# A change to a kernel

A Trainium2 kernel in raw Bass. Each change is traced through the code before it is run; then its result is given, and at the end why.

## The inputs

From the reference program:

~~~python
D_MODEL = 1024
BATCH = 1
SEQ = 1024
DEPTH = 2
N_META = 16
BLOCK = 128
PAD = BLOCK - N_META
WINDOW = 128
ROPE_THETA = 10000.0
HEAD_DIM = 64
A_HEADS = 4
A_KV_HEADS = 2
A_WIDTH = A_HEADS * HEAD_DIM
B_HEADS = 4
B_QK_DIM = HEAD_DIM
B_V_DIM = 2 * HEAD_DIM
B_WIDTH = B_HEADS * B_V_DIM
C_HEADS = 4
C_DK = HEAD_DIM
C_DV = HEAD_DIM
C_WIDTH = C_HEADS * C_DV
C_CHUNK = 16
D_MIX = A_WIDTH + B_WIDTH + C_WIDTH
IN_SPLITS = (A_WIDTH, A_KV_HEADS * HEAD_DIM, A_KV_HEADS * HEAD_DIM, A_WIDTH,
             2 * B_HEADS * B_QK_DIM, 2 * B_HEADS * B_QK_DIM, B_WIDTH, B_WIDTH,
             C_HEADS * C_DK, C_WIDTH, C_HEADS * C_DK, C_HEADS * C_DK, C_WIDTH)
N_IN = sum(IN_SPLITS)
ALPHA = (2 * DEPTH) ** 0.25
BETA = (8 * DEPTH) ** -0.25
LN_EPS = 1e-5
RMS_EPS = 1e-6
NEG = -1e30
F_MIN = 1e-30
kernel_name = "hymba_style_bidir_hybrid_block"
_drawn_inputs = setup_inputs
def setup_inputs(seed: int = 0) -> dict:
    key = jax.random.key(seed)
    ks = jax.random.split(key, 14)
    nrm = jax.random.normal
    return {
        "x": nrm(ks[0], (BATCH, SEQ, D_MODEL), jnp.float32),
        "meta": nrm(ks[1], (N_META, D_MODEL), jnp.float32),
        "emb_ln_g": 1.0 + 0.02 * nrm(ks[2], (D_MODEL,), jnp.float32),
        "emb_ln_b": 0.02 * nrm(ks[3], (D_MODEL,), jnp.float32),
        "w_in": nrm(ks[4], (DEPTH, D_MODEL, N_IN), jnp.float32) * D_MODEL ** -0.5,
        "w_out": nrm(ks[5], (DEPTH, D_MIX, D_MODEL), jnp.float32) * (D_MIX ** -0.5) * BETA,
        "a_sink": 0.5 * nrm(ks[6], (DEPTH, A_HEADS), jnp.float32),
        "b_lam": 0.1 * nrm(ks[7], (DEPTH, 4, B_QK_DIM), jnp.float32),
        "b_subln_w": 1.0 + 0.02 * nrm(ks[8], (DEPTH, B_WIDTH), jnp.float32),
        "c_lb_logits": 0.5 * nrm(ks[9], (DEPTH, C_HEADS * C_DK), jnp.float32),
        "c_norm_w": 1.0 + 0.02 * nrm(ks[10], (DEPTH, C_WIDTH), jnp.float32),
        "ln_g": 1.0 + 0.02 * nrm(ks[11], (DEPTH, D_MODEL), jnp.float32),
        "ln_b": 0.02 * nrm(ks[12], (DEPTH, D_MODEL), jnp.float32),
    }
def setup_inputs(seed=0):
    import zlib
    import numpy as np
    out = dict(_drawn_inputs(seed))
    spreads = {}
    factors = {'meta': 3.306,
     'a_sink': 64.0,
     'b_subln_w': 23.769,
     'c_lb_logits': 6.551,
     'c_norm_w': 25.026}
    for name, (base, spread) in spreads.items():
        noise = np.random.default_rng([zlib.crc32(name.encode()), seed]).standard_normal(out[name].shape)
        drawn = base * np.exp(spread * noise) if base else spread * noise
        out[name] = __import__('jax').numpy.asarray(drawn.astype(out[name].dtype))
    for name, factor in factors.items():
        out[name] = (out[name] * factor).astype(out[name].dtype)
    return out
~~~

## The kernel

This version passes the check below. Parts that the changes do not touch are left out, as marked.

~~~python
from contextlib import ExitStack
import numpy as np
import concourse.bass as bass
from concourse import mybir
ALU = mybir.AluOpType
ACT = mybir.ActivationFunctionType
F32 = mybir.dt.float32
F32R = mybir.dt.float32r
I32 = mybir.dt.int32
AX = mybir.AxisListType
P = 128
DM = 1024
DEPTH = 2
META = 16
HD = 64
REAL = 8
TILES = REAL + 1
MT = REAL
TOK = REAL * P + META
KT = DM // P
CW = 256
SCALE = HD ** -0.5
ALPHA = (2 * DEPTH) ** 0.25
LN_EPS, RMS_EPS, F_MIN, E_MAX, NEG = 1e-5, 1e-6, 1e-30, 1e37, -1e30
G_MAX = 1e19
LAM_INIT = [0.8 - 0.6 * float(np.exp(-0.3 * l)) for l in range(DEPTH)]
QA, KA, VA, GA, QB, KB, VB, GB, QC, IC, ZF, ZB, GC = (
    0, 256, 384, 512, 768, 1280, 1792, 2304, 2816, 3072, 3328, 3584, 3840)
LEVELS = 8
HALF = [0] + [2 ** (i - 1) for i in range(1, LEVELS)]
SPAN = [(0, 4 * P), (4 * P, TOK)]
def span(half, h):
    a, b = SPAN[half]
    return (a, b) if h <= META // 2 else (a, min(b, REAL * P))
SEG_N = [TOK if h <= META else REAL * P for h in (1, 2, 4, 8, 16, 32, 64, 128)]
SEG_LEN = [n // h for n, h in zip(SEG_N, (1, 2, 4, 8, 16, 32, 64, 128))]
SEG_AT = [sum(SEG_LEN[:i]) for i in range(8)]
SEG_ALL = sum(SEG_LEN)
GROUPS = ["C0", "C1", "A", "B0", "B1", "B2", "B3"]
Y_COL = {"A": 0, "B0": 256, "B1": 384, "B2": 512, "B3": 640, "C0": 768, "C1": 896}
Y_WIDTH = {g: 256 if g == "A" else 128 for g in GROUPS}
Y_SLOTS = 4
Y_LAG = 3
I_LAG = 2
H_LAG = 4
def rows(t):
    return META if t == MT else P
def q_tiles(l):
    return TILES if l < DEPTH - 1 else REAL
def cols(t):
    return slice(t * P, t * P + rows(t))
def numbered(keys):
    return {k: i + 1 for i, k in enumerate(keys)}
def chunks_of(group):
    if group[0] == "C":
        o = P * int(group[1])
        return [("qf", "T", [(QC + o, P), (ZF + o, P)]), ("b", "T", [(ZB + o, P)]),
                ("vg", "N", [(IC + o, P), (GC + o, P)])]
    if group == "A":
        return [("q", "N", [(QA, CW)]), ("kv", "N", [(KA, CW)]), ("g", "N", [(GA, CW)])]
    if group[0] == "B":
        o = P * int(group[1])
        return [("qk", "N", [(QB + o, P), (KB + o, P)]), ("vg", "N", [(VB + o, P), (GB + o, P)])]
    return [(c, "N", [(c * CW, CW)]) for c in range(DM // CW)]
CHUNKS = [(l, g, *c) for l in range(DEPTH) for g in [*GROUPS, "O"] for c in chunks_of(g)]
CHUNK = {(l, g, name): i for i, (l, g, name, _, _) in enumerate(CHUNKS)}
CHUNK_DMAS = np.cumsum([len(c[4]) for c in CHUNKS]).tolist()
T_PIECES = [(0, 348), (348, 346), (694, 346)]
S_PIECES = [(0, 348), (348, 348), (696, 344)]
S_W = 348
PHASES = ["I"] + [(l, g) for l in range(DEPTH) for g in [*GROUPS, "O"]]
PHASE = {k: i for i, k in enumerate(PHASES)}
def window(t):
    if t == MT:
        return 0, 1
    return max(t - 1, 0), min(t + 1, REAL - 1) - max(t - 1, 0) + 1
def units(l, g, name):
    if g[0] == "C" and name != "vg":
        return [(f, j) for f in range(2 if name == "qf" else 1) for j in range(3)]
    if g == "O" or (g == "A" and name in ("q", "g")):
        return list(range(q_tiles(l)))
    return list(range(TILES))
def level_fills(half, lev):
    a = 4 * half
    out = [(a, 2), (a + 2, 2)]
    if half and HALF[lev] <= META // 2:
        out.append((MT, 1))
    return out
def level_steps():
    steps = [(lev, half) for lev in range(LEVELS) for half in range(2)]
    return [(lev, half, i if i < TILES else None) for i, (lev, half) in enumerate(steps)]
def b_passes(l):
    heads = [None] + [g for g in GROUPS if g[0] == "B"] + [None]
    return list(zip(heads, heads[1:]))
def b_steps(l, g, nx):
    made = [(c, x) for c in ("qk", "vg") for x in units(l, nx, c)] if nx else []
    made = [made[i:i + 2] for i in range(0, len(made), 2)]
    n = q_tiles(l) if g else 0
    steps = max(n, len(made) + 1 if made else 0)
    made = made + [[]] * (steps - len(made))
    return [(t if t < n else None, made[t], made[t - 1] if t else []) for t in range(steps)]
def b_step(l, g, t, k):
    steps = [(h, u) for h in GROUPS if h[0] == "B" for u in range(q_tiles(l))]
    i = steps.index((g, t)) + k
    return steps[i] if 0 <= i < len(steps) else None
def heads_of(made, j):
    return made[j][1] if j < len(made) and made[j][0] == "qk" else None
def bank_plan():
    used, plan = [0] * 8, {}
    def add(key, bank):
        plan[key] = (bank, used[bank])
        used[bank] += 1
    def transposed(what, l, tiles, beside_scores=False):
        for t in tiles:
            for j in range(2):
                add((what, l, t, j), j if beside_scores else 2 + 2 * (t % 2) + j)
# ... lines 117 to 175 left out
BANK = bank_plan()
HT = [("h", 0, TILES)] + [x for l in range(DEPTH) for x in
                          [("y", l, q_tiles(l))] + ([("h", l + 1, TILES)] if l < DEPTH - 1 else [])]
T_SPLIT = numbered([(w, l, t, j) for w, l, n in HT for t in range(n) for j in range(2)])
NORM = numbered([("I", t) for t in range(TILES)] + [(l, t) for l in range(DEPTH) for t in range(q_tiles(l))])
HEADS_IN = [(l, g, x, t) for l in range(DEPTH) for g in GROUPS if g[0] != "C"
            for x in (("q", "kv") if g == "A" else ("qk",)) for t in units(l, g, x)]
ROPE = numbered(HEADS_IN)
QK_HI = numbered(HEADS_IN)
Y_OUT = numbered([(l, g, t) for l in range(DEPTH) for g in GROUPS for t in range(q_tiles(l))])
LEVEL = numbered([(l, g, lev, half) for l in range(DEPTH) for g in GROUPS if g[0] == "C"
                  for lev in range(LEVELS) for half in range(2)])
SEG = numbered([(l, g, lev, half) for l in range(DEPTH) for g in GROUPS if g[0] == "C"
                for lev in range(LEVELS + 1) for half in range(2)])
C_PAIR = numbered([(l, g) for l in range(DEPTH) for g in GROUPS if g[0] == "C"])
RSTD = numbered([("I", t) for t in range(TILES)] + [x for l in range(DEPTH) for x in
                [(l, g, t) for g in GROUPS if g != "A" for t in range(q_tiles(l))]
                + [(l, t) for t in range(q_tiles(l))]])
A_HEAD = numbered([(l, t, h) for l in range(DEPTH) for t in range(q_tiles(l)) for h in range(4)])
B_COMP = numbered([(l, g, t, c) for l in range(DEPTH) for g in GROUPS if g[0] == "B"
                   for t in range(q_tiles(l)) for c in range(2)])
B_STEP = numbered([(l, g, t) for l in range(DEPTH) for g in GROUPS if g[0] == "B" for t in range(q_tiles(l))])
A_PV = numbered([(l, t, h) for l in range(DEPTH) for t in range(q_tiles(l)) for h in range(3)])
GATE = numbered([(l, g, t) for l in range(DEPTH) for g in GROUPS
# ... lines 200 to 223 left out
BAND_W = 400 + 272 + 144
CONSTS = shape_constants()
def band_columns(t):
    if t == MT:
        return slice(672, 816)
    if t == REAL - 1:
        return slice(400, 672)
    return slice(P, 400) if t == 0 else slice(0, 400)
def build(nc, x, meta, emb_ln_g, emb_ln_b, w_in, w_out, a_sink, b_lam, c_lb_logits, norm_cols,
          ln_g, ln_b, eye, rope_cos, rope_sin, pair_mask, band_mask, out):
    top = ExitStack()
    def sb(stack, name, shape, dt=F32):
        return stack.enter_context(nc.sbuf_tensor(name, shape, dt))
    def sem(name):
        return top.enter_context(nc.semaphore(name))
    h_dram = nc.dram_tensor("h_dram", (TILES, P, DM), F32, kind="Internal").ap()
    y_dram = nc.dram_tensor("y_dram", (TILES, P, DM), F32, kind="Internal").ap()
# ... lines 241 to 251 left out
    y_stage = sb(top, "y_stage", [P, Y_SLOTS, 256])
# ... lines 253 to 281 left out
    KF_, QB_, QF_, KB_ = range(4)
    qk = sb(sc, "qk", [P, 4, TOK])
    q_c = sb(sc, "q_c", [P, TOK])
    seg = sb(sc, "seg", [P, 2, SEG_ALL])
    k_pair = sb(sc, "k_pair", [P, 2, TOK])
# ... lines 287 to 297 left out
    v_a = sb(sa, "v_a", [P, TILES, P])
# ... lines 299 to 303 left out
    pT_a = sb(sa, "pT_a", [P, 2, 4, P])
# ... lines 305 to 322 left out
    psum = top.enter_context(nc.psum_tensor("psum", [P, 8, 512], F32))
# ... lines 324 to 364 left out
    block = top.enter_context(nc.Block())
    def view(t, p0, np_, off, dims):
        full = t[:]
        width = full.ap[0][0]
        return bass.AP(tensor=full.tensor, offset=p0 * width + off, ap=[[width, np_], *dims])
    def h_rows(h, j, t):
        return h[:, 0:KT * TOK].rearrange("p (k c) -> p k c", k=KT)[:, 4 * j:4 * j + 4, cols(t)]
    def slot_of(g):
        return (int(g[1]) + 1) % 2
    def bank(key):
        return BANK[key][0]
    def wait_free(eng, key):
        b, n = BANK[key]
        if n:
            eng.wait_ge(released[b], n)
    def wait_filled(eng, key):
        b, n = BANK[key]
        eng.wait_ge(filled[b], n + 1)
    def wait_read(eng, key):
        b, n = BANK[key]
        eng.wait_ge(released[b], n + 1)
    def phase_start(eng, key):
        before = PHASES[PHASE[key] - 1]
        if before == "I":
            wait_read(eng, ("h", 0, TILES - 1, 1))
        elif before[1] == "O":
            wait_read(eng, ("h", before[0] + 1, TILES - 1, 1))
        else:
            wait_y(eng, *before, q_tiles(before[0]) - 1)
    def wait_y(eng, l, g, t):
        if g[0] == "B":
            eng.wait_ge(b_y, B_STEP[l, g, t])
        else:
            wait_read(eng, ("o", l, g, t))
    def level_ap(lev, side, p0, np_, a, n):
        h = HALF[lev]
        left, right = (KF_, KB_) if side == "k" else (QB_, QF_)
        return view(qk, p0, np_, left * TOK + a, [[2 * h, n // (2 * h)], [(right - left) * TOK + h, 2], [1, h]])
    def k_sum():
        return state[:, 0].rearrange("p t c -> p (t c)")[:, 0:TOK]
    @block.sync
    def _(sp):
        def load_ln(g_ap, b_ap):
            sp.dma_start(ln_w[:, 0], g_ap.partition_broadcast(P)).then_inc(ln_in, 16)
            sp.dma_start(ln_w[:, 1], b_ap.partition_broadcast(P)).then_inc(ln_in, 16)
        for t in range(REAL):
            sp.dma_start(hbuf[:, t], x[0, t * P:(t + 1) * P, :]).then_inc(rows_in[t], 16)
            if t == 0:
                sp.dma_start(ident[:], eye).then_inc(ident_in, 16)
                load_ln(emb_ln_g, emb_ln_b)
        sp.dma_start(hbuf[0:META, MT], meta).then_inc(rows_in[MT], 16)
        def load_chunk(i):
            l, g, name, kind, parts = CHUNKS[i]
            if i:
                sp.wait_ge(w_split, i)
            w = (w_out if g == "O" else w_in)[l].rearrange("(k p) n -> p k n", p=P)
            at = 0
            for c0, n in parts:
                sp.dma_start(w_raw[:, :, at:at + n], w[:, :, c0:c0 + n]).then_inc(w_loaded, 16)
                at += n
        def save_h(l, n):
            for t in range(n):
                sp.wait_ge(h_ready, NORM["I" if l < 0 else l, t])
                if l == DEPTH - 1:
                    sp.dma_start(out[0, t * P:(t + 1) * P, :], hbuf[:, t]).then_inc(out_saved, 16)
                else:
                    sp.dma_start(h_dram[t, 0:rows(t)], hbuf[0:rows(t), t]).then_inc(h_saved, 16)
# ... lines 432 to 445 left out
        for l in range(DEPTH):
            if l:
                phase_start(sp, (l - 1, "O"))
            for g in GROUPS:
# ... lines 450 to 452 left out
                for t in range(q_tiles(l)):
# ... lines 454 to 456 left out
                    sp.dma_start(y_dram[t, 0:rows(t), c:c + Y_WIDTH[g]],
                                 y_stage[0:rows(t), n % Y_SLOTS, 0:Y_WIDTH[g]]).then_inc(y_saved[n % Y_SLOTS], 16)
                    if g == GROUPS[-1]:
                        for s in range(Y_SLOTS):
# ... lines 461 to 474 left out
    def _(pool):
# ... lines 476 to 492 left out
        def add_ln_bias(l, tiles):
            for t in tiles:
                pool.wait_ge(scaled, NORM[l, t])
                row = hbuf[0:rows(t), t, :]
                pool.tensor_tensor(row, row, ln_w[0:rows(t), 1, :], ALU.add).then_inc(h_ready, 1)
# ... lines 498 to 500 left out
        for i, (l, g, name, _, _) in enumerate(CHUNKS):
            if i + 1 < len(CHUNKS):
                split_chunk(i + 1)
            if g == "O" and name == DM // CW - 1:
                add_ln_bias(l, range(q_tiles(l)))
    @block.tensor
    def _(pe):
        def split_product(out_ap, lhs, rhs, ks=range(KT)):
            for k in ks:
                for a, b in ((0, 0), (1, 0), (0, 1)):
                    last = nc.tensor.matmul(out_ap, lhs[a](k), rhs[b](k), start=k == 0 and a + b == 0,
                                            stop=k == KT - 1 and b == 1)
            return last
        def half_unit(l, g, name, x, h):
            key = ("unit", l, g, name, x)
            i, b = CHUNK[l, g, name], bank(key)
            if h == 0:
                pe.wait_ge(w_split, i + 1)
                wait_free(pe, key)
            last = split_product(psum[:, b, 0:CW],
                                 [lambda k, h=h: h[:, k * TOK + x * P:k * TOK + (x + 1) * P] for h in (hT_hi, hT_lo)],
                                 [lambda k, w=w: w[:, i % 2, k, 0:CW] for w in (w_hi, w_lo)],
                                 range(h * KT // 2, (h + 1) * KT // 2))
            if h == 1:
                last.then_inc(filled[b], 1)
        def project(l, g, name, kind, only=None):
            heads = g != "O" and name in HEAD_T
            last_chunk = g == "O" and name == DM // CW - 1 and l < DEPTH - 1
            if heads and g == "A":
                phase_start(pe, (l, g))
            i = CHUNK[l, g, name]
            pe.wait_ge(w_split, i + 1)
            for x in units(l, g, name) if only is None else [only]:
                key = ("unit", l, g, name, x)
                b = bank(key)
                if g == "O" and name == 0:
                    for j in range(2):
                        wait_read(pe, ("y", l, x, j))
                wait_free(pe, key)
                if kind == "T":
                    f, (a, n) = x[0], T_PIECES[x[1]]
                    last = split_product(
                        psum[:, b, 0:n],
                        [lambda k, w=w: w[:, i % 2, k, f * P:(f + 1) * P] for w in (w_hi, w_lo)],
                        [lambda k, h=h: h[:, k * TOK + a:k * TOK + a + n] for h in (hT_hi, hT_lo)])
                else:
                    last = split_product(
                        psum[:, b, 0:CW],
                        [lambda k, h=h: h[:, k * TOK + x * P:k * TOK + (x + 1) * P] for h in (hT_hi, hT_lo)],
                        [lambda k, w=w: w[:, i % 2, k, 0:CW] for w in (w_hi, w_lo)])
                last.then_inc(filled[b], 1)
                if heads and x:
                    transposes_of(l, g, name, x - 1)
                if last_chunk and x >= H_LAG - 1:
                    transpose_h(l, x - H_LAG + 1)
            if heads:
                transposes_of(l, g, name, units(l, g, name)[-1])
            if last_chunk:
                for t in range(TILES - H_LAG + 1, TILES):
                    transpose_h(l, t)
        def transpose_h(l, t):
            pe.wait_ge(h_ready, NORM[l, t])
            transpose_rows("h", l + 1, t, hbuf[:, t])
        def transpose_y(l, t):
            pe.wait_ge(y_in[t % 2], 16 * (sum((q_tiles(m) + 1 - t % 2) // 2 for m in range(l)) + t // 2 + 1))
            transpose_rows("y", l, t, y_load[:, t % 2])
        def transpose_rows(what, l, t, src):
            for j in range(2):
                key = (what, l, t, j)
                b = bank(key)
                wait_free(pe, key)
                for k in range(4):
                    c = (4 * j + k) * P
                    last = nc.tensor.transpose(psum[:, b, k * P:k * P + rows(t)], src[0:rows(t), c:c + P],
                                               ident[0:rows(t), 0:rows(t)])
                last.then_inc(filled[b], 1)
        def mix_c(l, g):
            phase_start(pe, (l, g))
            for lev, half, vg_tile in level_steps():
                h = HALF[lev]
                pe.wait_ge(level_selected, LEVEL[l, g, lev, half])
                pe.wait_ge(seg_ready, SEG[l, g, lev, half])
                for first, n in level_fills(half, lev):
                    key = ("level", l, g, lev, first)
                    b = bank(key)
                    wait_free(pe, key)
                    for j in range(n):
                        a, m = (first + j) * P, rows(first)
                        q_ap = q_c[:, a:a + m] if lev == 0 else level_ap(lev, "q", 0, P, a, m)
                        for hh in range(2):
                            at = (2 * j + hh) * m
                            o_ap = psum[0:m, b, at:at + m]
                            if lev:
                                o_ap = o_ap.rearrange("p (n s h) -> p n s h", s=2, h=h)
                            last = nc.tensor.matmul(o_ap, k_pair[:, hh, a:a + m], q_ap, start=True, stop=True)
                    last.then_inc(filled[b], 1)
                if vg_tile is not None:
                    project(l, g, "vg", "N", vg_tile)
            for half in range(2):
                pe.wait_ge(seg_ready, SEG[l, g, LEVELS, half])
            def k_transposes(t):
                key = ("knat", l, g, t)
                wait_free(pe, key)
                for d, slot in enumerate((KF_, KB_)):
                    last = nc.tensor.transpose(psum[0:rows(t), bank(key), d * P:(d + 1) * P],
                                               qk[:, slot, cols(t)], ident[:])
                last.then_inc(filled[bank(key)], 1)
            order = [MT, *range(REAL)]
            k_transposes(order[0])
            for i, t in enumerate(order):
                if i + 1 < TILES:
                    k_transposes(order[i + 1])
                key = ("u", l, g, t)
                wait_free(pe, key)
                wait_read(pe, ("knat", l, g, t))
                wait_read(pe, ("unit", l, g, "vg", t))
                for d in range(2):
                    last = nc.tensor.matmul(psum[:, bank(key), d * P:(d + 1) * P], k_nat[0:rows(t), i % 2, d, :],
                                            v_c[0:rows(t), t, :], start=True, stop=True)
                last.then_inc(filled[bank(key)], 1)
            pe.wait_ge(state_ready, C_PAIR[l, g])
            pe.wait_ge(scores_c_ready, C_PAIR[l, g])
            for t in range(q_tiles(l)):
                key = ("o", l, g, t)
                b, m = bank(key), rows(t)
                wait_free(pe, key)
                first = True
                for d, slot in enumerate((QF_, QB_)):
                    if t == (MT, REAL - 1)[d]:
                        continue
                    nc.tensor.matmul(psum[0:m, b, 0:P], qk[:, slot, cols(t)], state[:, d, t, :],
                                     start=first, stop=False)
                    first = False
                for hh in range(2):
                    s_ap = pc_meta[:, hh, :] if t == MT else pc[:, t, hh, :]
                    last = nc.tensor.matmul(psum[0:m, b, hh * HD:(hh + 1) * HD], s_ap,
                                            v_c[0:m, t, hh * HD:(hh + 1) * HD], start=False, stop=hh == 1)
                last.then_inc(filled[b], 1)
        def stacked(out_ap, q_ap, kh_ap, kl_ap):
            nc.tensor.matmul(out_ap, q_ap, kh_ap, start=True, stop=False)
            return nc.tensor.matmul(out_ap, q_ap, kl_ap, start=False, stop=True)
        def transposes_of(l, g, x, t):
            key, n, src = HEAD_T[x](l, g, t)
            pe.wait_ge(roped, ROPE[l, g, x, t])
            wait_free(pe, key)
            for j in range(n):
                last = nc.tensor.transpose(psum[:, bank(key), j * P:(j + 1) * P],
                                           src[:, t % 2, j].rearrange("p d c -> p (d c)"), ident[:])
            last.then_inc(filled[bank(key)], 1)
        HEAD_T = {"q": lambda l, g, t: (("qT", l, g, t), 4, twice_a),
                  "kv": lambda l, g, t: (("kT", l, g, t), 2, twice_a),
                  "qk": lambda l, g, t: (("qkT", l, g, t), 4, twice_b)}
        def mix_a(l):
# ... lines 654 to 658 left out
            def scores(t, h):
# ... lines 660 to 665 left out
                wait_free(pe, key)
                q_ap = qkT_a[:, h, cols(t)]
                stacked(psum[0:m, b, 0:n * P], q_ap, qkT_a[:, 4 + h // 2, f * P:(f + n) * P],
                        klT_a[:, h // 2, f * P:(f + n) * P])
                last = stacked(psum[0:m, b, n * P:n * P + META], q_ap, qkT_a[:, 4 + h // 2, cols(MT)],
                               klT_a[:, h // 2, cols(MT)])
                last.then_inc(filled[b], 1)
            def attend(t):
                f, n = window(t)
                m = rows(t)
                o_key = ("o", l, g, t)
                def p_transposes(h):
                    key = ("pT", l, g, t, h)
                    b = bank(key)
                    pe.wait_ge(a_exp, A_HEAD[l, t, h])
                    wait_free(pe, key)
                    for j in range(n):
                        nc.tensor.transpose(psum[:, b, j * P:j * P + m], s_a[0:m, t % 2, h, j * P:(j + 1) * P],
                                            ident[0:m, 0:m])
                    last = nc.tensor.transpose(psum[0:META, b, n * P:n * P + m],
                                               s_a[0:m, t % 2, h, n * P:n * P + META], ident[0:m, 0:m])
                    last.then_inc(filled[b], 1)
                p_transposes(0)
                project(l, g, "g", "N", t)
                for h in range(4):
                    if h < 3:
                        p_transposes(h + 1)
                    scores(t + 1, h)
                    wait_read(pe, ("pT", l, g, t, h))
                    if h == 0:
                        wait_free(pe, o_key)
                    for j in range(n + 1):
                        kr = P if j < n else META
                        last = nc.tensor.matmul(psum[0:m, bank(o_key), h * P:(h + 1) * P],
                                                pT_a[0:kr, h % 2, j, 0:m], v_a[0:kr, f + j if j < n else MT, :],
                                                start=j == 0, stop=j == n)
                    last.then_inc(a_pv if h < 3 else filled[bank(o_key)], 1)
            for h in range(4):
                scores(0, h)
            for t in range(q_tiles(l)):
                attend(t)
        def pass_b(l, g, nx):
            def scores(step, c):
                if step is None:
                    return
                g, t = step
                sl = slot_of(g)
                if t == 0:
                    wait_read(pe, ("qkT", l, g, TILES - 1))
                m = rows(t)
                key = ("s", l, g, t, c)
                b = bank(key)
                wait_free(pe, key)
                for i, (a, n) in enumerate(S_PIECES):
                    last = stacked(psum[0:m, b + i, 0:n], qkT_b[:, sl, c, cols(t)], qkT_b[:, sl, 2 + c, a:a + n],
                                   klT_b[:, sl, c, a:a + n])
                last.then_inc(filled[b], 1)
            def transposes(t, j):
                m = rows(t)
                key = ("aT", l, g, t, j)
                b = bank(key)
                wait_free(pe, key)
                for i in range(3):
                    k = 3 * j + i
                    last = nc.tensor.transpose(psum[:, b, i * P:i * P + m], p0_b[0:m, B_STEP[l, g, t] % 2, k * P:(k + 1) * P],
                                               ident[0:m, 0:m])
                last.then_inc(filled[b], 1)
            def values(t):
                m = rows(t)
                key = ("o", l, g, t)
                if t == 0:
                    wait_read(pe, ("unit", l, g, "vg", TILES - 1))
                wait_free(pe, key)
                for k in range(TILES):
                    if k % 3 == 0:
                        wait_read(pe, ("aT", l, g, t, k // 3))
                    last = nc.tensor.matmul(psum[0:m, 0, 0:P], aT_b[:, k, 0:m], v_b[:, slot_of(g), k, :],
                                            start=k == 0, stop=k == TILES - 1)
                last.then_inc(filled[0], 1)
# ... lines 745 to 793 left out
    def _(act):
        n_sca = [0]
        def then(ins):
            n_sca[0] += 1
            ins.then_inc(sca, 1)
            act.wait_ge(sca, n_sca[0])
        def hi_of_rows(what, l, t):
            for j in range(2):
                key = (what, l, t, j)
                wait_filled(act, key)
                nc.scalar.copy(h_rows(hT_hi, j, t),
                               psum[:, bank(key), :].rearrange("p (k c) -> p k c", k=4)[:, :, 0:rows(t)]).then_inc(hi_split, 1)
        def rstd_of(l, t):
            m = rows(t)
            act.wait_ge(var_ready, NORM[l, t])
            then(nc.scalar.activation(rstd[0:m, t, 0:1], mean_var[0:m, t, 1:2], ACT.Ln, bias=eps_ln[0:m]))
            then(nc.scalar.activation(rstd[0:m, t, 0:1], rstd[0:m, t, 0:1], ACT.Exp, scale=-0.5))
            then(nc.scalar.activation(rstd[0:m, t, 1:2], mean_var[0:m, t, 0:1], ACT.Copy, scale=rstd[0:m, t, 0:1]))
            then(nc.scalar.activation(rstd[0:m, t, 1:2], rstd[0:m, t, 1:2], ACT.Copy, scale=-1.0))
            nc.scalar.activation(hbuf[0:m, t, :], hbuf[0:m, t, :], ACT.Identity, scale=rstd[0:m, t, 0:1],
                                 bias=rstd[0:m, t, 1:2]).then_inc(rstd_ready, 1)
# ... lines 815 to 823 left out
        def evac_c(l, g):
            for name in ("qf", "b"):
                for f, j in units(l, g, name):
# ... lines 827 to 831 left out
                    if name == "qf" and f == 0:
                        nc.scalar.copy(q_c[:, a:a + n], src)
                        slot = QB_
                    else:
                        slot = KF_ if name == "qf" else KB_
                    nc.scalar.activation(qk[:, slot, a:a + n], src, ACT.Exp, scale=-1.0).then_inc(released[b], 1)
        def mix_c(l, g):
            for i, (lev, half, vg_tile) in enumerate(level_steps()):
# ... lines 840 to 842 left out
                a, e = span(half, HALF[lev])
                for hh in range(2):
                    p0 = hh * HD
                    src = k_sum()[p0:p0 + HD, a:e] if lev == 0 else level_ap(lev, "k", p0, HD, a, e - a)
                    dst = k_pair[p0:p0 + HD, hh, a:e]
                    if lev:
                        dst = dst.rearrange("p (n s h) -> p n s h", s=2, h=HALF[lev])
                    ins = nc.scalar.copy(dst, src)
                ins.then_inc(level_selected, 1)
                x = level_steps()[i - 1][2] if i else None
                if x is not None:
# ... lines 854 to 857 left out
                    nc.scalar.activation(ge_c[:, x, :], psum[:, bank(key), P:2 * P], ACT.Exp, scale=-1.0)\
                        .then_inc(released[bank(key)], 1)
            for i, t in enumerate([MT, *range(REAL)]):
                key = ("knat", l, g, t)
                wait_filled(act, key)
                if i >= 2:
                    wait_filled(act, ("u", l, g, [MT, *range(REAL)][i - 2]))
                m = rows(t)
                nc.scalar.copy(k_nat[0:m, i % 2], psum[0:m, bank(key), 0:2 * P].rearrange("p (d c) -> p d c", d=2))\
                    .then_inc(released[bank(key)], 1)
            sigmoid_of((l, g, None), ge_c[:])
            for t in range(q_tiles(l)):
                key = ("o", l, g, t)
                wait_filled(act, key)
                m = rows(t)
                for hh in range(2):
                    then(nc.scalar.activation(k_nat[0:m, 0, 0, hh * HD:(hh + 1) * HD],
                                              psum[0:m, bank(key), hh * HD:(hh + 1) * HD], ACT.Square,
                                              accum_out=sumsq[0:m, t, hh:hh + 1]))
                then(nc.scalar.activation(rstd[0:m, t, :], sumsq[0:m, t, :], ACT.Ln, bias=eps_rms[0:m], scale=1.0 / HD))
                nc.scalar.activation(rstd[0:m, t, :], rstd[0:m, t, :], ACT.Exp, scale=-0.5).then_inc(rstd_ready, 1)
        def sigmoid_of(key, ge):
            act.wait_ge(gate_den, GATE[key])
            then(nc.scalar.activation(ge, ge, ACT.Ln))
            nc.scalar.activation(ge, ge, ACT.Exp, scale=-1.0).then_inc(gate_sig, 1)
        def evac_n(l, g, name, x, copies, exps):
            key = ("unit", l, g, name, x)
            wait_filled(act, key)
            b = bank(key)
            for dst, a, n in copies:
                ins = nc.scalar.copy(dst, psum[:, b, a:a + n])
            if exps:
                dst, a, n = exps
                ins = nc.scalar.activation(dst, psum[:, b, a:a + n], ACT.Exp, scale=-1.0)
            ins.then_inc(released[b], 1)
        def qk_hi_of(key, dst, n, m):
            wait_filled(act, key)
            nc.scalar.copy(dst, psum[:, bank(key), 0:n * P].rearrange("p (s c) -> p s c", s=n)[:, :, 0:m])\
                .then_inc(qk_hi, 1)
        def evac_heads(l, g, x, key_of, nat, dst, n, more):
            us = units(l, g, x)
            for t in [*us, None]:
                if t is not None:
                    if ROPE[l, g, x, t] > 2:
                        act.wait_ge(roped, ROPE[l, g, x, t] - 2)
                    evac_n(l, g, x, t, [(nat[:, t % 2, 0:n * HD], 0, n * HD)] + more(t), None)
                if t != 0:
                    u = us[-1] if t is None else t - 1
                    qk_hi_of((key_of, l, g, u), dst[:, :, cols(u)], n, rows(u))
        def group_a(l):
# ... lines 908 to 910 left out
            def exps(t, h):
                if t >= q_tiles(l):
                    return
                m, i = rows(t), t % 2
                w = window(t)[1] * P + META
                act.wait_ge(a_masked, A_HEAD[l, t, h])
                nc.scalar.activation(s_a[0:m, i, h, 0:w], s_a[0:m, i, h, 0:w], ACT.Exp, scale=SCALE,
                                     bias=neg_max[0:m, i, h:h + 1], accum_out=row_sum[0:m, i, h:h + 1])\
                    .then_inc(a_exp, 1)
                nc.scalar.activation(sink_exp[0:m, i, h:h + 1], sink_sb[0:m, l, h:h + 1], ACT.Exp,
                                     bias=neg_max[0:m, i, h:h + 1]).then_inc(a_sinks, 1)
            def evac_probs(t, h):
# ... lines 923 to 932 left out
                nc.scalar.copy(pT_a[:, h % 2, 0:n, 0:m], src[:, 0:n, 0:m])
                nc.scalar.copy(pT_a[0:META, h % 2, n, 0:m], src[0:META, n, 0:m]).then_inc(released[bank(key)], 1)
            for h in range(3):
                exps(0, h)
# ... lines 937 to 946 left out
            def evac_unit(made, j):
                if j >= len(made):
                    return
                name, x = made[j]
                if name == "qk":
                    act.wait_ge(roped, ROPE[l, nx, "qk", x] - (2 if x else 1))
                    evac_n(l, nx, name, x, [(n_b[:, x % 2, :], 0, 256)], None)
                else:
                    if GATE[l, nx, x] > 4:
                        act.wait_ge(gate_ready, GATE[l, nx, x] - 4)
                    evac_n(l, nx, name, x, [(v_b[:, slot_of(nx), x, :], 0, P), (g_b[:, slot_of(nx), x, :], P, P)],
                           (ge_b[:, x % 4, :], P, P))
            def sigmoids(before):
                for name, x in before:
                    if name == "vg":
                        sigmoid_of((l, nx, x), ge_b[:, x % 4, :])
            def evac_transposed(before, j):
                x = heads_of(before, j)
                if x is not None:
                    qk_hi_of(("qkT", l, nx, x), qkT_b[:, slot_of(nx), :, cols(x)], 4, rows(x))
# ... lines 967 to 982 left out
            def evac_probs(t, j):
                key = ("aT", l, g, t, j)
                b, m = bank(key), rows(t)
                wait_filled(act, key)
                if b_step(l, g, t, -1) and j == 0:
                    wait_filled(act, ("o", l, *b_step(l, g, t, -1)))
                nc.scalar.copy(aT_b[:, 3 * j:3 * j + 3, 0:m],
                               psum[:, b, 0:3 * P].rearrange("p (k c) -> p k c", k=3)[:, :, 0:m])\
                    .then_inc(released[b], 1)
# ... lines 992 to 1048 left out
    def _(dve):
        n_vec = [0]
        def then(ins):
            n_vec[0] += 1
            ins.then_inc(vec, 1)
            dve.wait_ge(vec, n_vec[0])
        tt, ts, stt = nc.vector.tensor_tensor, nc.vector.tensor_scalar, nc.vector.scalar_tensor_tensor
        def release(key):
            dve.sem_inc(released[bank(key)], 1)
        def lo_of_rows(what, l, t):
            for j in range(2):
                key = (what, l, t, j)
                dve.wait_ge(hi_split, T_SPLIT[key])
                tt(h_rows(hT_lo, j, t),
                   psum[:, bank(key), :].rearrange("p (k c) -> p k c", k=4)[:, :, 0:rows(t)],
                   h_rows(hT_hi, j, t).bitcast(F32), ALU.subtract).then_inc(released[bank(key)], 1)
        def ln_stats(l, t):
            m = rows(t)
            for i in range(2):
                then(nc.vector.bn_stats(stats[0:m, t, i, :], hbuf[0:m, t, i * 512:(i + 1) * 512]))
            nc.vector.bn_aggr(mean_var[0:m, t, :], stats[0:m, t, :, :].rearrange("p a b -> p (a b)")).then_inc(var_ready, 1)
        def ln_apply(l, t):
            m = rows(t)
            dve.wait_ge(rstd_ready, RSTD[l, t])
            row = hbuf[0:m, t, :]
            tt(row, row, ln_w[0:m, 0, :], ALU.mult).then_inc(scaled, 1)
# ... lines 1075 to 1109 left out
        def y_slot(l, g, t):
            n = Y_OUT[l, g, t]
            s = n % Y_SLOTS
            before = (n - 1) // Y_SLOTS if s else n // Y_SLOTS - 1
            if before > 0:
                dve.wait_ge(y_saved[s], 16 * before)
            return s
        def group_c(l, g):
            p = int(g[1])
            oml, lbp = one_lb[:, l, p:p + 1], lb[:, l, p:p + 1]
            then(nc.vector.memset(k_pair[HD:P, 0, :], 0.0))
            then(nc.vector.memset(k_pair[0:HD, 1, :], 0.0))
            for name in ("qf", "b"):
                for fb, j in units(l, g, name):
                    wait_read(dve, ("unit", l, g, name, (fb, j)))
                    a, n = T_PIECES[j]
                    if name == "qf" and fb == 0:
                        qe = qk[:, QB_, a:a + n]
                        then(ts(qe, qe, 1.0, None, ALU.add))
                        then(nc.vector.reciprocal(qe, qe))
                        then(tt(q_c[:, a:a + n], q_c[:, a:a + n], qe, ALU.mult))
                        continue
                    d, slot = (0, KF_) if name == "qf" else (1, KB_)
# ... lines 1133 to 1135 left out
                    then(nc.vector.reciprocal(f, f))
                    then(stt(k, k, oml, f, ALU.mult, ALU.mult))
                    then(ts(f, f, oml, lbp, ALU.mult, ALU.add))
                    then(ts(f, f, F_MIN, None, ALU.max))
            then(tt(k_sum(), qk[:, KF_, :], qk[:, KB_, :], ALU.add))
            dve.sem_inc(seg_ready, 2)
            then(tt(qk[:, QF_, :], q_c[:], seg[:, 0, 0:TOK], ALU.mult))
            then(tt(qk[:, QB_, :], q_c[:], seg[:, 1, 0:TOK], ALU.mult))
            dve.sem_inc(seg_ready, 2)
            for i, (lev, half, _) in enumerate(level_steps()):
# ... lines 1146 to 1150 left out
                for first, n in fills:
                    key = ("level", l, g, lev, first)
                    wait_filled(dve, key)
                    m = rows(first)
                    if first == MT:
                        then(nc.vector.copy_predicated(
                            pc_meta[:], view(pair_sb, 0, META, lev * P, [[0, 2], [1, META]]).bitcast(I32),
# ... lines 1158 to 1168 left out
            gate_sum(ge_c[:])
            uu = k_pair[:].rearrange("p h t -> p (h t)")[:, 0:TILES * P].rearrange("p (t d c) -> p t d c", d=2, c=HD)
            for t in [MT, *range(REAL)]:
                key = ("u", l, g, t)
                wait_filled(dve, key)
                src = psum[:, bank(key), 0:2 * P].rearrange("p (d c) -> p d c", d=2)
                for p0 in (0, HD):
                    then(nc.vector.tensor_copy(uu[p0:p0 + HD, t], src[p0:p0 + HD, :, p0:p0 + HD]))
                release(key)
            fwd = [MT, *range(REAL)]
            bwd = [*range(REAL - 1, -1, -1), MT]
            for i in range(TILES - 1):
                for d, order in ((0, fwd), (1, bwd)):
                    a, b_ = order[i], order[i + 1]
                    for p0 in (0, HD):
                        ps = slice(p0, p0 + HD)
                        if i == 0:
                            ins = nc.vector.tensor_copy(state[ps, d, b_, ps], uu[ps, a, d, :])
                        else:
                            tot = seg[ps, d, SEG_AT[7] + a:SEG_AT[7] + a + 1]
                            ins = stt(state[ps, d, b_, ps], state[ps, d, a, ps], tot, uu[ps, a, d, :],
                                      ALU.mult, ALU.add)
                        if d and p0:
                            then(ins)
            dve.sem_inc(state_ready, 1)
            gate_apply((l, g, None), g_c[:], ge_c[:])
            dve.wait_ge(gate_ready, GATE[l, g, None])
            for t in range(q_tiles(l)):
# ... lines 1197 to 1199 left out
                s = y_slot(l, g, t)
                for hh in range(2):
                    hs = slice(hh * HD, (hh + 1) * HD)
                    ins = stt(y_stage[0:m, s, hs], psum[0:m, bank(key), hs], rstd[0:m, t, hh:hh + 1],
                              g_c[0:m, t, hs], ALU.mult, ALU.mult)
                ins.then_inc(released[bank(key)], 1)
        def extend_segments(lev, half):
            h = HALF[lev]
# ... lines 1208 to 1218 left out
        def rope(l, g, x, t, nat, dup, n, tmp):
# ... lines 1220 to 1225 left out
            for dst, src in ((0, HD // 2), (HD // 2, 0)):
                ins = tt(view(tmp, 0, P, 256 + dst, [[HD, n], [1, HD // 2]]),
                         view(nat, 0, P, base + src, [[HD, n], [1, HD // 2]]),
                         view(sin_sb, 0, P, t * HD + dst, [[0, n], [1, HD // 2]]), ALU.mult)
            then(ins)
            if t >= 2:
                wait_filled(dve, ({"q": "qT", "kv": "kT", "qk": "qkT"}[x], l, g, t - 2))
# ... lines 1233 to 1236 left out
        def heads(l, g, x, key_of, nat, dup, n, tmp, *parts):
            for t in [*units(l, g, x), None]:
                if t is not None:
                    rope(l, g, x, t, nat, dup, n, tmp)
                if t != 0:
                    u = units(l, g, x)[-1] if t is None else t - 1
                    qk_lo_of(l, g, x, u, (key_of, l, g, u), *parts)
        def qk_lo_of(l, g, x, t, key, qkT, klT, nq, k0, nk):
            dve.wait_ge(qk_hi, QK_HI[l, g, x, t])
            m = rows(t)
            src = psum[:, bank(key), :].rearrange("p (s c) -> p s c", s=4)
            if nq:
                dst = qkT[HD:P, 0:nq, cols(t)]
                ins = tt(dst, src[HD:P, 0:nq, 0:m], dst.bitcast(F32), ALU.subtract)
            if nk:
                ins = tt(klT[:, 0:nk, cols(t)], src[:, nq:nq + nk, 0:m], qkT[:, k0:k0 + nk, cols(t)].bitcast(F32),
                         ALU.subtract)
            ins.then_inc(released[bank(key)], 1)
        def gate_sum(ge):
            ts(ge, ge, G_MAX, 1.0, ALU.min, ALU.add).then_inc(gate_den, 1)
        def gate_apply(key, gn, ge):
            dve.wait_ge(gate_sig, GATE[key])
            tt(gn, gn, ge, ALU.mult).then_inc(gate_ready, 1)
        def group_a(l):
# ... lines 1261 to 1264 left out
                if t >= q_tiles(l):
                    return
                m, i = rows(t), t % 2
                w = window(t)[1] * P + META
                key = ("s", l, g, t, h)
                wait_filled(dve, key)
                if t >= 2:
                    wait_filled(dve, ("pT", l, g, t - 2, h))
                then(nc.vector.tensor_tensor_reduce(s_a[0:m, i, h, 0:w], psum[0:m, bank(key), 0:w],
                                                    band_sb[0:m, band_columns(t)], 1.0, NEG, ALU.add, ALU.max,
                                                    row_max[0:m, i, h:h + 1]))
                release(key)
                then(ts(neg_max[0:m, i, h:h + 1], row_max[0:m, i, h:h + 1], SCALE, sink_sb[0:m, l, h:h + 1],
                        ALU.mult, ALU.max))
                ts(neg_max[0:m, i, h:h + 1], neg_max[0:m, i, h:h + 1], -1.0, None, ALU.mult).then_inc(a_masked, 1)
            for h in range(4):
                mask(0, h)
            for t in range(q_tiles(l)):
                m, i = rows(t), t % 2
                for h in range(4):
                    mask(t + 1, h)
                    if h == 1:
                        wait_read(dve, ("unit", l, g, "g", t))
                        gate_sum(ge_a[:, i, :])
                gate_apply((l, g, t), g_a[:, i, :], ge_a[:, i, :])
                dve.wait_ge(gate_ready, GATE[l, g, t])
                dve.wait_ge(a_sinks, A_HEAD[l, t, 3])
                then(tt(inv_sum[0:m, i, :], row_sum[0:m, i, :], sink_exp[0:m, i, :], ALU.add))
                then(nc.vector.reciprocal(inv_sum[0:m, i, :], inv_sum[0:m, i, :]))
                key = ("o", l, g, t)
                wait_filled(dve, key)
                s = y_slot(l, g, t)
                for h in range(4):
                    v0 = h * P + (h // 2) * HD
                    ins = stt(y_stage[0:m, s, h * HD:(h + 1) * HD], psum[0:m, bank(key), v0:v0 + HD],
                              inv_sum[0:m, i, h:h + 1], g_a[0:m, i, h * HD:(h + 1) * HD], ALU.mult, ALU.mult)
                ins.then_inc(released[bank(key)], 1)
        def pads_b():
            for j in range(2):
                nc.vector.memset(p0_b[:, j, TOK:], 0.0)
            for c in range(2):
                then(nc.vector.memset(psum[:, 4 + 3 * c, TOK - 2 * S_W:S_W], NEG))
            dve.sem_inc(b_pad, 1)
        def pass_b(l, g, nx):
            def lo_of(before, j):
                x = heads_of(before, j)
                if x is not None:
                    qk_lo_of(l, nx, "qk", x, ("qkT", l, nx, x), qkT_b[:, slot_of(nx)], klT_b[:, slot_of(nx)], 2, 2, 2)
            def finish_unit(made, j):
                if j >= len(made):
                    return
                name, x = made[j]
                if name == "qk":
                    rope(l, nx, "qk", x, n_b, twice_b, 4, rb)
                else:
                    wait_read(dve, ("unit", l, nx, "vg", x))
                    gate_sum(ge_b[:, x % 4, :])
            def finish_gates(before):
                for name, x in before:
                    if name == "vg":
                        gate_apply((l, nx, x), g_b[:, slot_of(nx), x, :], ge_b[:, x % 4, :])
            def finish(step):
                g, t = step
                m, i = rows(t), B_STEP[l, g, t] % 2
                dve.wait_ge(rstd_ready, RSTD[l, g, t])
                then(stt(coef[0:m, i, 1:2], rstd[0:m, t, 0:1], 1.0 - LAM_INIT[l], inv_sum[0:m, i, 0:1],
                         ALU.mult, ALU.mult))
                s = y_slot(l, g, t)
                stt(y_stage[0:m, s, 0:P], o_b[0:m, i, :], coef[0:m, i, 1:2], g_b[0:m, slot_of(g), t, :],
                    ALU.mult, ALU.mult).then_inc(b_y, 1)
            def maximum(step, c):
                if step is None:
                    return
                g, t = step
                m, i = rows(t), B_STEP[l, g, t] % 2
                key = ("s", l, g, t, c)
                b = bank(key)
                wait_filled(dve, key)
                if b_step(l, g, t, -2) and c == 0:
                    wait_filled(dve, ("aT", l, *b_step(l, g, t, -2), 2))
                then(nc.vector.tensor_reduce(row_max[0:m, i, c:c + 1], psum[0:m, b:b + 3, 0:S_W], AX.XY, ALU.max))
                ts(neg_max[0:m, i, c:c + 1], row_max[0:m, i, c:c + 1], -SCALE, None, ALU.mult).then_inc(b_max, 1)
            def combine(step):
# ... lines 1348 to 1354 left out
                then(nc.vector.reciprocal(inv_sum[0:m, i, 0:2], row_sum[0:m, i, 0:4:2]))
                then(stt(coef[0:m, i, 0:1], inv_sum[0:m, i, 1:2], neg_lam[0:m, l:l + 1], row_sum[0:m, i, 0:1],
                         ALU.mult, ALU.mult))
                then(stt(fscale[0:m, i, :], inv_sum[0:m, i, 0:1], 1.0 / P, inv_sum[0:m, i, 0:1],
                         ALU.mult, ALU.mult))
                stt(p0_b[0:m, i, 0:TOK], p1_b[0:m, :], coef[0:m, i, 0:1], p0_b[0:m, i, 0:TOK],
                    ALU.mult, ALU.add).then_inc(b_comb, 1)
            if g == "B0":
# ... lines 1363 to 1384 left out
        for l in range(DEPTH):
# ... lines 1386 to 1398 left out
            for c in range(DM // CW):
                for t in units(l, "O", c):
# ... lines 1401 to 1406 left out
                    part = hbuf[0:rows(t), t, c * CW:(c + 1) * CW]
                    then(stt(part, part, ALPHA, psum[0:rows(t), bank(key), 0:CW], ALU.mult, ALU.add))
                    release(key)
                    if c == DM // CW - 1:
# ... lines 1411 to 1419 left out
N_CONSTS = 4 + 2 + DEPTH * 2
_INS = ["x", "meta", "emb_ln_g", "emb_ln_b", "w_in", "w_out", "a_sink", "b_lam", "c_lb_logits", "norm_cols",
        "ln_g", "ln_b"]
def kernel(**inputs):
# ... lines 1424 to 1429 left out
    for name, a in [(n, inputs[n]) for n in _INS] + list(CONSTS.items()):
        a = np.ascontiguousarray(a)
        arrays[f"in_{name}"] = a
        args.append(nc.dram_tensor(f"in_{name}", a.shape, mybir.dt.from_np(a.dtype), kind="ExternalInput").ap())
    args.append(nc.dram_tensor("out", (1, REAL * P, DM), F32, kind="ExternalOutput").ap())
# ... lines 1435 to 1438 left out
~~~

## The check

Each version is built for the chip and then run in the instruction-level simulator with its race detector on. The run must end, and the outputs must be finite and agree with the reference within bounds. A version can fail by a data race, a semaphore race, a deadlock, NaN or inf, wrong values, a read of memory that it has not written, or a refusal by the build. The simulator fills memory that was never written with NaN and refuses most reads of bytes that still belong to an earlier tile.

## Change 1, to the kernel above

~~~diff
--- before.py
+++ after.py
@@ -592,7 +592,9 @@
                             o_ap = psum[0:m, b, at:at + m]
                             if lev:
                                 o_ap = o_ap.rearrange("p (n s h) -> p n s h", s=2, h=h)
-                            last = nc.tensor.matmul(o_ap, k_pair[:, hh, a:a + m], q_ap, start=True, stop=True)
+                            p0 = hh * HD
+                            q_ap = q_c[p0:p0 + HD, a:a + m] if lev == 0 else level_ap(lev, "q", p0, HD, a, m)
+                            last = nc.tensor.matmul(o_ap, k_pair[p0:p0 + HD, hh, a:a + m], q_ap, start=True, stop=True)
                     last.then_inc(filled[b], 1)
                 if vg_tile is not None:
                     project(l, g, "vg", "N", vg_tile)
~~~

### Trace

1. The diff has one hunk, inside the tensor engine's `mix_c`, in the level-score loop.
   - It adds `p0 = hh * HD`, giving 0 or 64.
   - It rebuilds `q_ap` on 64 partitions from `q_c` or `qk`.
   - It narrows the stationary operand from `k_pair[:, hh, ...]` to `k_pair[p0:p0 + HD, hh, ...]`.
   - The output `psum[0:m, b, at:at + m]`, `start=True`, the waits and the single increment of `filled[b]` are unchanged. The earlier full-height `q_ap` assignment is dead.

2. Is the product still the same? `group_c` runs `memset(k_pair[HD:P, 0, :], 0.0)` and `memset(k_pair[0:HD, 1, :], 0.0)`. The scalar engine writes `k_pair[p0:p0 + HD, hh, a:e]` only. The old 128-row contraction therefore added 64 zero products for each head. For hh=0 the new one keeps rows 0-63, and for hh=1 rows 64-127. These are exactly the rows written, so the sum is unchanged.

3. Do the new access patterns name the right bytes?
   - Level 0, tile 0, hh=1: `q_c[64:128, 0:128]` against `k_pair[64:128, 1, 0:128]`, 64 rows each.
   - Level 3, tile 5, hh=1: h=4, a=640, m=128. `level_ap` gives `view(qk, 64, 64, QB_*TOK + 640, [[8, 16], [..., 2], [1, 4]])`, which is 128 columns. `view` adds `p0 * width` and keeps dim 0 as the row step.
   - Last trip, level 7, tile 7: h=64, a=896, dims [[128,1],[...,2],[1,64]], 128 columns.
   - MT at level 4: h=8, m=16, dims [[16,1],[...,2],[1,8]], 16 columns.
   
   Both operands start at partition 0 or at partition 64, so the row position agrees and is one of 0/32/64/96. The output starts at partition 0. Shapes and start positions are legal.

4. Are the sources ready? The PE still waits `level_selected` and `seg_ready` before the fills. Both heads' copies precede the increment attached to the second copy. The new reads are subsets of the old reads, so no new producer is needed. The later overwrite of `k_pair` by `uu` meets fewer reads than before. Nothing opens there.

5. Can the two heads' matmuls now overlap in the array? Before, both used all 128 rows, hence all four row groups. Now hh=0 occupies rows 0-63 and hh=1 rows 64-127, disjoint row tiles of the same 64-row mode. The Trainium skill's TensorE page describes matmuls on disjoint row groups as running concurrently, starting a few ns apart. In-order start and completion does not keep their streams apart.

6. Where do those two write? Take half 0, level 0, first=0, n=2, m=128, with one key and therefore one bank b:
   - j=0, hh=0: columns 0-127 from row tile 0.
   - j=0, hh=1: columns 128-255 from row tile 64.
   - j=1, hh=0: columns 256-383 from row tile 0.
   - j=1, hh=1: columns 384-511 from row tile 64.
   
   All cover partitions 0-127, hence all four quadrants of bank b. In a middle trip, level 4 with first=4, the placement is identical. The MT fill writes columns 0-15 and 16-31 on partitions 0-15, again in one bank. Every width is at least 16 fp32 columns.

7. Does anything separate the pair? Between the two `nc.tensor.matmul` calls there is no `wait_ge`. Only the last one carries `.then_inc(filled[b], 1)`. The bank comes from `bank(key)`, whose plan is partly left out, but the key does not contain hh, so both heads share it whatever the plan says. The PSUM page of the Trainium skill says that different row tiles may not access one bank at the same time, and that two such writes into one bank × quadrant raise `PSUM_COLLISION` at four or more columns. Disjoint columns give no protection.

8. Does older code already place such a pair? `pT_a[0:kr, ...]` mixes kr=128 and kr=16, and `k_nat[0:rows(t)]` mixes 16 and 128. All of these start at row 0 and share row group 0, so those pairs are not disjoint row tiles. The zero-padded `k_pair` gave full-height operands. The hunk is the first printed place with disjoint row groups into one bank.

9. Could `start=True` damage the neighbour's columns? It clears bits, not data, and each output is a single closed product. With `pc` selected after `filled[b]`, finite values would be right if no collision occurred.

10. Weighing: arithmetic, shapes, producers and deadlock all close. The remaining fault is the unordered pair of row-tile writes into one PSUM bank, met at the first level fill of layer 0, group C0. The forecast is a PSUM bank conflict reported as a race. The uncertainty is whether the detector models concurrency between row tiles; if it does not, the values agree and the version passes.

Verdict before the run: it fails with a data race (chance of passing: 36 in 100).

### Result

The version failed with a data race.

~~~text
PsumBankConflict: PSUM bank conflict (core 0): PE WRITE(psum) and the earlier PE WRITE(psum) both use PSUM bank 2, partitions 0-31, and nothing orders them: the earlier instruction is PE instruction #289 and engine PE is only synchronized with PE instructions through #288. PSUM collision: two Tensor Engine matmuls from different row tiles (stationary operands at SBUF partitions 0 and 64, tiling mode 64x128) write the same PSUM bank quadrant (partitions 0-127 and 0-127) without ordering. The PE array runs different row tiles of one tiling mode concurrently; on trn2 this is NRT error 1004 (PSUM_COLLISION) at 4 or more fp32 columns per matmul and silently wrong sums at 1-2 columns.
Prior Instruction I-1210 :  PE Matmult wait:S[bank2_released]>=5 out=[dt.float32@psum_set+1024:[[4096, 128], [1, 128]]] in=[dt.float32@q_c_set:[[1040, 64], [1, 128]], dt.float32@k_pair_set:[[2080, 64], [1, 128]]] start_tensor_calc=True stop_tensor_calc=True tile_size=(64, 128) tile_position=(0, 0) 
Current Instruction I-1211 :  PE Matmult out=[dt.float32@psum_set+1152:[[4096, 128], [1, 128]]] in=[dt.float32@q_c_set+66560:[[1040, 64], [1, 128]], dt.float32@k_pair_set+134160:[[2080, 64], [1, 128]]] start_tensor_calc=True stop_tensor_calc=True tile_size=(64, 128) tile_position=(64, 0) 
~~~

## Trying a fix

Step 7 found this fault. I-1210 and I-1211 are the `hh` = 0 and 1 matmuls of one `j`, at rows 0 and 64, writing bank 2 (offsets 1024 and 1152). A repair must make head 1 wait for head 0's completion; no other printed pair needs it.

~~~diff
--- before.py
+++ after.py
@@ -322,4 +322,5 @@
     y_load = qkT_b[:, 1].bitcast(F32).rearrange("p s t -> p (s t)")[:, 0:2 * DM].rearrange("p (s c) -> p s c", s=2)
     psum = top.enter_context(nc.psum_tensor("psum", [P, 8, 512], F32))
+    level_rows = sem("level_rows")
     filled = [sem(f"bank{b}_filled") for b in range(8)]
     released = [sem(f"bank{b}_released") for b in range(8)]
@@ -506,4 +507,5 @@
     @block.tensor
     def _(pe):
+        n_level_rows = [0]
         def split_product(out_ap, lhs, rhs, ks=range(KT)):
             for k in ks:
@@ -585,8 +587,11 @@
                     b = bank(key)
                     wait_free(pe, key)
-                    for j in range(n):
-                        a, m = (first + j) * P, rows(first)
-                        q_ap = q_c[:, a:a + m] if lev == 0 else level_ap(lev, "q", 0, P, a, m)
-                        for hh in range(2):
+                    for hh in range(2):
+                        if hh:
+                            n_level_rows[0] += 1
+                            last.then_inc(level_rows, 1)
+                            pe.wait_ge(level_rows, n_level_rows[0])
+                        for j in range(n):
+                            a, m = (first + j) * P, rows(first)
                             at = (2 * j + hh) * m
                             o_ap = psum[0:m, b, at:at + m]
~~~

Each fill issues all head 0 products, waits for the last to complete, then issues head 1. Matmuls complete in order, so one increment per fill covers both `j`. Output columns and the `filled` count stay the same; `level_rows` reaches 148. A later fill of the bank passes `wait_free`. The risks are the semaphore total, which is partly unprinted, and the 64-row MT tiles, which the first failure hid. Both look small. Chance of passing: 88 in 100.

The patched version passed the check.

The run confirms that waiting on `level_rows` orders the heads, and that the 64-row MT tiles build and give agreeing values; no chip ran the patched version. One pair was overlooked before the run: in the loop order of the change, head 1 of `j` = 0 is followed by head 0 of `j` = 1 in the same bank, also from different row tiles and with no wait between them. The patch removes that pair by issuing every head 0 product of a fill first. Making head 1 wait is also not the only possible repair, since a separate bank for each head would meet the rule too. The patch cures the fault and keeps the half-height products. It gives up the overlap of the two row tiles within a fill, which sharing one bank forbids anyway. On the printed lines the two `k_pair` memsets in `group_c` no longer serve the level scores.

## Why change 1 failed

The deciding rule is stated by the message and by the Trainium skill's PSUM page: writes from different row tiles of one tiling mode into one bank × quadrant need an order between them. Before the change, zero padding made every level-score operand 128 rows high, so both heads used the whole array and no such pair existed. A chip would be harmed: error 1004 was measured at four or more columns, and this pair has 128.

The trace in hindsight. Steps 5 to 7 decided it, and step 7 needed no line of the omitted `bank_plan`. The message confirms the predicted shared bank and the two row tiles. It also settles the doubt in step 10: the checker does model row tiles of one mode as concurrent. That the layer and group were 0 and C0 is likely, not named. The patched version's pass agrees with steps 2 to 4: products, access patterns and producers of the narrowed operands held.

To carry over. When a change narrows matmul operands to partition slices with different row positions, here 0 and 64, check whether matmuls that nothing orders then fall in different row tiles and write the same PSUM bank and quadrant; zero-padded full-height operands may have been what kept them apart.
